# A change to a kernel

A Trainium2 kernel in Tile. Each change is traced through the code before it is run; then its result is given, and at the end why.

## The inputs

From the reference program:

~~~python
D_MODEL = 1024
BATCH = 1
SEQ = 512
DEPTH = 1
MLA_HEADS = 8
MLA_Q_LORA = 256
MLA_KV_LORA = 128
MLA_NOPE = 64
MLA_ROPE = 32
MLA_V = 64
MLA_QK = MLA_NOPE + MLA_ROPE
MLA_WIDTH = MLA_HEADS * MLA_V
ROPE_THETA = 10000.0
FOX_HEADS = 8
FOX_HEAD_DIM = 64
FOX_WIDTH = FOX_HEADS * FOX_HEAD_DIM
Q_BLOCK = 128
IN_SPLIT_SIZES = (MLA_Q_LORA, MLA_KV_LORA, MLA_ROPE, FOX_WIDTH, FOX_WIDTH, FOX_WIDTH, FOX_HEADS, D_MODEL, D_MODEL)
IN_COLS = MLA_Q_LORA + MLA_KV_LORA + MLA_ROPE + 3 * FOX_WIDTH + FOX_HEADS + 2 * D_MODEL
N_EXPERTS = 64
N_GROUPS = 8
TOPK_GROUPS = 4
TOP_K = 6
D_EXPERT = 256
D_SHARED = 256
ROUTED_SCALE = 2.5
EXPERT_BLOCK = 128
N_MOD = 6
NORM_EPS = 1e-6
NEG_INF = -1e30
kernel_name = 'adaln_mla_fox_gated_hybrid_moe'
_drawn_inputs = setup_inputs
def setup_inputs(seed: int = 0) -> dict:
    key = jax.random.key(seed)
    ks = jax.random.split(key, 25)
    L, D, E = DEPTH, D_MODEL, N_EXPERTS
    def gain(k, shape):
        return 1.0 + 0.02 * jax.random.normal(k, shape, jnp.float32)
    offset = jax.random.randint(ks[2], (BATCH, 1), 0, 1024, dtype=jnp.int32)
    return {
        'x': jax.random.normal(ks[0], (BATCH, SEQ, D), jnp.float32),
        'c': jax.random.normal(ks[1], (BATCH, D), jnp.float32),
        'positions': jnp.arange(SEQ, dtype=jnp.int32)[None, :] + offset,
        'w_mod': dense_init(ks[3], (L, D, N_MOD * D), D, 0.5),
        'b_mod': 0.02 * jax.random.normal(ks[4], (L, N_MOD * D), jnp.float32),
        'g_mix_norm': gain(ks[5], (L, D)),
        'w_in': dense_init(ks[6], (L, D, IN_COLS), D),
        'b_forget': 1.0 + 3.0 * jax.random.uniform(ks[7], (L, FOX_HEADS), jnp.float32),
        'g_q_lat': gain(ks[8], (L, MLA_Q_LORA)),
        'w_q_up': dense_init(ks[9], (L, MLA_Q_LORA, MLA_HEADS * MLA_QK), MLA_Q_LORA),
        'g_kv_lat': gain(ks[10], (L, MLA_KV_LORA)),
        'w_kv_up': dense_init(ks[11], (L, MLA_KV_LORA, MLA_HEADS * (MLA_NOPE + MLA_V)), MLA_KV_LORA),
        'w_o_mla': dense_init(ks[12], (L, MLA_WIDTH, D), MLA_WIDTH),
        'w_o_fox': dense_init(ks[13], (L, FOX_WIDTH, D), FOX_WIDTH),
        'w_out': dense_init(ks[14], (L, D, D), D),
        'g_ffn_norm': gain(ks[15], (L, D)),
        'w_router': dense_init(ks[16], (L, D, E), D),
        'b_router': 0.01 * jax.random.normal(ks[17], (L, E), jnp.float32),
        'w_exp_gate': dense_init(ks[18], (L, E, D, D_EXPERT), D),
        'w_exp_up': dense_init(ks[19], (L, E, D, D_EXPERT), D),
        'w_exp_down': dense_init(ks[20], (L, E, D_EXPERT, D), D_EXPERT),
        'w_sh_gate': dense_init(ks[21], (L, D, D_SHARED), D),
        'w_sh_up': dense_init(ks[22], (L, D, D_SHARED), D),
        'w_sh_down': dense_init(ks[23], (L, D_SHARED, D), D_SHARED),
        'g_final': gain(ks[24], (D,)),
    }
def setup_inputs(seed=0):
    import zlib
    import numpy as np
    out = dict(_drawn_inputs(seed))
    spreads = {}
    factors = {'g_mix_norm': 3.602,
     'g_q_lat': 8.0,
     'g_kv_lat': 7.517,
     'g_final': 8.437,
     'g_ffn_norm': 2.889}
    for name, (base, spread) in spreads.items():
        noise = np.random.default_rng([zlib.crc32(name.encode()), seed]).standard_normal(out[name].shape)
        drawn = base * np.exp(spread * noise) if base else spread * noise
        out[name] = __import__('jax').numpy.asarray(drawn.astype(out[name].dtype))
    for name, factor in factors.items():
        out[name] = (out[name] * factor).astype(out[name].dtype)
    return out
~~~

## The kernel

This version passes the check below. Parts that the changes do not touch are left out, as marked.

~~~python
import math
from contextlib import ExitStack
import numpy as np
import concourse.bass as bass
import concourse.tile as tile
from concourse import mybir
from concourse.bass import ds
F32 = mybir.dt.float32
F32R = mybir.dt.float32r
BF = mybir.dt.bfloat16
I32 = mybir.dt.int32
I16 = mybir.dt.int16
U32 = mybir.dt.uint32
AF = mybir.ActivationFunctionType
ALU = mybir.AluOpType
AX = mybir.AxisListType
PSUM = bass.MemoryType.PSUM
DRAM = bass.MemoryType.DRAM
D = 1024
S = 512
NT = S // 128
KD = D // 128
EPS = 1e-6
NEG = -1e30
MAGIC = 12582912.0
MAN, WB, LASTM = ["DVE", "Pool", "Activation"], 1, 1
WARM = 11, 26, 10
FILL = (3, 3, 4, 2, 2, 1)
SEEDED, LAG = 2, 2
GUB, KS, DLAG = 2, 4, 2
TG, NB, WIDE, NORD = 2, 2, 256, (0, 1)
SE = 1, 0, 3
PUSH, PUSH2 = (0, 1, 4), (0, 0, 2, 1)
EARLY = 1
SPL = (4, 7)
HOLD = 0
HREST = (1, 2, 3)
FOL = 1
SEQ = (((2, 3), ()), ((3, 3), ["n0"]), ((2, 2), ()), ((3, 2), ["s0", "n1", "r0"]), ((2, 1), ()), ((3, 1), ["s1", "p0", "r1"]),
       ((2, 0), ()), ((3, 0), ["n2", "n3", "c0", "p1", "s2", "s3", "c1", "r2", "p2", "c2", "r3", "h0", "p3", "c3"]))
SEQ = [(p, [(t[0], int(t[1])) for t in todo]) for p, todo in SEQ]
PW = {0: 3, 1: 3}
CHM, SOB, SOC = 0, 2, 2
ENTRY = "e1 g1 s0 s1 f0 u1 s2 s3 f1 s4 s5 s6 s7 s8 d1 e3 g3 u3"
BYACT, HALVES = 1, 2
MODS, GST, MODE = 2, 8, ["vvvvvvvv"] * 4
E0 = 4
UNITS = [3] * E0 + [4] + [3] * 10 + [2] * 41 + [1] * 8
def make_layout():
    small = [r for r in range(E0, 64) if UNITS[r] == 1]
    big = [r for r in range(E0, 64) if UNITS[r] > 2]
    mid = [r for r in range(E0, 64) if UNITS[r] == 2]
    head = [r for e in range(E0) for r in (e, small.pop(0))]
    spread = []
    for group in (big, mid):
        spread += [((i + 0.5) / len(group), r) for i, r in enumerate(group)]
    ranks = head + [r for _, r in sorted(spread)] + small
    layout, at = [], 0
    for r in ranks:
        pieces, left = [], UNITS[r]
        while left:
            n = min(left, 4 - at % 4)
            pieces.append((at // 4, at % 4, n, UNITS[r] - left))
            at, left = at + n, left - n
        layout.append((r, pieces))
    assert at % 4 == 0
    return layout, at // 4
LAYOUT, TILES = make_layout()
def two_pi_parts():
    rest, parts = 2.0 * math.pi, []
    for _ in range(3):
        e = math.floor(math.log2(rest)) - 7
        q = math.floor(rest / 2.0 ** e) * 2.0 ** e
        parts.append(q)
        rest -= q
    return parts + [rest]
def build(ctx, tc, a, out, dbg=None):
    nc = tc.nc
    V, A, G, PE, SP = nc.vector, nc.scalar, nc.gpsimd, nc.tensor, nc.sync
    f = lambda ap: ap.bitcast(F32)
    def dump(name, ap):
        if dbg is not None and name in dbg:
            SP.dma_start(dbg[name], ap)
    def pool(name, bufs=1, stack=ctx, **kw):
        if kw.get("space") is not DRAM:
            kw["reuse_waits"] = "tile"
        return stack.enter_context(tc.tile_pool(name=name, bufs=bufs, **kw))
    const = pool("const")
    dram = pool("dram", space=DRAM)
    ident = const.tile([128, 128], F32, name="ident")
    G.memset(ident, 1.0)
    G.affine_select(ident, ident, [[1, 128]], ALU.is_equal, 0.0, base=0, channel_multiplier=-1)
    ones = const.tile([128, 128], F32, name="ones")
    G.memset(ones, 1.0)
    mh = const.tile([128, 4], F32, name="mh")
    G.memset(mh, -0.5)
    modd = dram.tile([6 * D], F32, name="modd")
    w_mod, w_in = a["w_mod"][0], a["w_in"][0]
    gst = ExitStack()
    gp = pool("gp", 1, stack=gst)
    identb = gp.tile([128, 128], BF, name="identb")
    V.tensor_copy(identb, ident)
    tri = gp.tile([128, 128], BF, name="tri")
    G.memset(tri, 0.0)
    G.affine_select(tri, tri, [[-1, 128]], ALU.is_ge, NEG, base=0, channel_multiplier=1)
    gates = [[gp.tile([128, S], F32, name=f"gate{j}{b}") for b in range(KD)] for j in range(2)]
    p1 = ExitStack()
    hpool = pool("hpool", stack=p1, side="right")
    hH = hpool.tile([128, KD, S], F32R, name="hH")
    hL = hpool.tile([128, KD, S], F32R, name="hL")
    cs = hpool.tile([128, 8, 32], F32, name="cs")
    wpool = pool("wpool", 2, stack=p1, side="right")
    ps = ExitStack()
    mm_p = pool("mm_p", 3, stack=ps, space=PSUM)
    tr_p = pool("tr_p", 2, stack=ps, space=PSUM)
    s_p = pool("s_p", 2, stack=ps, space=PSUM)
    o_p = pool("o_p", 1, stack=ps, space=PSUM)
    idle = o_p.tile([128, S], F32, name="idle", tag="oc")
    def warm(n):
        for _ in range(n):
            PE.matmul(idle[:, 0:128], ident, ident, start=True, stop=True)
    warm(WARM[0])
    def mm3(o, l, r, start, stop):
        PE.matmul(o, l[0], r[0], start=start, stop=False)
        PE.matmul(o, l[1], r[0], start=False, stop=False)
        return PE.matmul(o, l[0], r[1], start=False, stop=stop)
    def split(H, L, src, he, le):
        if he is A:
            A.copy(H, src)
        else:
            he.tensor_copy(H, src)
        return le.tensor_tensor(L, src, f(H), ALU.subtract)
    wiv = w_in.rearrange("(k p) n -> p k n", p=128)
    wmv = w_mod.rearrange("(p k) n -> p k n", k=8)
    xr = a["x"][0].rearrange("(i p) d -> p i d", p=128)
    lst = ExitStack()
    wup = pool("wup", 1, stack=lst)
    def up_weights():
        wq = wup.tile([128, 2, 8, 96], F32, name="wq")
        SP.dma_start(wq, a["w_q_up"][0].rearrange("(k p) (h c) -> p k h c", p=128, c=96))
        wqH = wup.tile([128, 2, 8, 128], F32R, name="wqH")
        wqL = wup.tile([128, 2, 8, 128], F32R, name="wqL")
        for k in range(2):
            nH = lambda t: t[:, k, 0:4].rearrange("p a (b c) -> p (a b) c", c=64)
            rH = lambda t: t[:, k, 4:6].rearrange("p a (b c) -> p (a b) c", c=32)
            s0 = lambda t: t[:, k, 6:8].rearrange("p a (b c) -> p (a b) c", c=32)[:, :, 0:16]
            s1 = lambda t: t[:, k, 6:8].rearrange("p a (b c) -> p (a b) c", c=32)[:, :, 16:32]
            for sel, src in ((nH, wq[:, k, :, 0:64]), (rH, wq[:, k, :, 64:96]),
                             (s0, wq[:, k, :, 80:96]), (s1, wq[:, k, :, 64:80])):
                split(sel(wqH), sel(wqL), src, A, G)
        wk = wup.tile([128, 8, 128], F32, name="wk")
        SP.dma_start(wk, a["w_kv_up"][0].rearrange("p (h c) -> p h c", c=128))
        wkH = wup.tile([128, 2, 8, 64], F32R, name="wkH")
        wkL = wup.tile([128, 2, 8, 64], F32R, name="wkL")
        for j in range(2):
            split(wkH[:, j], wkL[:, j], wk[:, :, j * 64:(j + 1) * 64], A, G)
        return wqH, wqL, wkH, wkL
    cosT, sinT, ang, posi = gates[1][4:8]
    def rope_tables():
        ropec = const.tile([128, 2], F32, name="ropec")
        SP.dma_start(ropec, a["rope_c"])
        SP.dma_start(posi.bitcast(I32), bass.AP(tensor=a["positions"].tensor, offset=a["positions"].offset,
                                                ap=[[0, 128], [1, S]]))
        V.tensor_copy(ang, posi.bitcast(I32))
        V.tensor_scalar(ang, ang, ropec[:, 0:1], None, op0=ALU.mult)
        V.tensor_scalar(cosT, ang, 1.0 / (2.0 * math.pi), MAGIC, op0=ALU.mult, op1=ALU.add)
        yield
        V.tensor_scalar(cosT, cosT, MAGIC, None, op0=ALU.subtract)
        for n, c in enumerate(two_pi_parts()):
            V.scalar_tensor_tensor(ang, cosT, -c, ang, op0=ALU.mult, op1=ALU.add)
            if n % 2:
                yield
        V.tensor_scalar(ang, ang, 3.1415925, -3.1415925, op0=ALU.min, op1=ALU.max)
        A.activation(sinT, ang, AF.Sin, scale=ropec[:, 1:2])
        A.activation(cosT, ang, AF.Sin, scale=0.5)
        yield
        V.tensor_tensor(cosT, cosT, cosT, ALU.mult)
        V.tensor_scalar(cosT, cosT, -2.0, 1.0, op0=ALU.mult, op1=ALU.add)
        yield
    with ExitStack() as st:
        px = pool("px", 1, stack=st)
        crow = px.tile([128, 8], F32, name="crow")
        SP.dma_start(crow, a["c"].rearrange("o (p k) -> (o p) k", p=128))
        vec = px.tile([24, 128], F32, name="vec", tag="mk", bufs=2)
        SP.dma_start(vec[0:16], a["b_mod"][:, 0:2 * D].rearrange("o (r c) -> (o r) c", c=128))
        SP.dma_start(vec[16:24], a["g_mix_norm"].rearrange("o (r c) -> (o r) c", c=128))
        x = px.tile([128, NT, D], F32, name="x")
        wA = px.tile([128, KD, S], F32, name="wA")
        G.memset(wA[:, :, 456:512], 0.0)
        wG = wpool.tile([128, KD, 256], F32, name="wG", tag="raw")
        def load_k(k):
            w = px.tile([128, 8, 256], F32, name="wm", bufs=3)
            SP.dma_start(w[:, :, 0:128], wmv[:, :, k * 128:(k + 1) * 128])
            SP.dma_start(w[:, :, 128:256], wmv[:, :, D + k * 128:D + (k + 1) * 128])
            if k == 0:
                for i in range(NT):
                    SP.dma_start(x[:, i], xr[:, i])
                SP.dma_start(wA[:, :, 416:432], wiv[:, :, 400:416])
                SP.dma_start(wA[:, :, 432:448], wiv[:, :, 384:400])
                SP.dma_start(wA[:, :, 448:456], wiv[:, :, 1952:1960])
            SP.dma_start(wA[:, k, 0:416], wiv[:, k, 0:416])
            SP.dma_start(wG[:, k], wiv[:, k, 1960:2216])
            return w
        wm = [load_k(0), load_k(1)]
        ce = px.tile([128, 8], F32, name="ce")
        A.activation(ce, crow, AF.Exp, scale=-1.0)
        V.tensor_scalar(ce, ce, 1.0, None, op0=ALU.add)
        V.reciprocal(ce, ce)
        V.tensor_tensor(ce, ce, crow, ALU.mult)
        V.tensor_copy(cs, ce[:, :, None].to_broadcast([128, 8, 32]))
        sel4 = px.tile([128, 1], F32, name="sel4")
        V.tensor_reduce(sel4, ident[:, 0:128:32], AX.X, ALU.add)
        vps = tr_p.tile([128, S], F32, name="vps", tag="tr")
        PE.transpose(vps[:, 0:24], vec, ident[0:24, 0:24])
        vcol = px.tile([128, 24], F32, name="vcol")
        V.tensor_copy(vcol[:, 0:8], vps[:, 0:8])
        V.tensor_scalar(vcol[:, 8:16], vps[:, 8:16], 1.0, None, op0=ALU.add)
        V.tensor_copy(vcol[:, 16:24], vps[:, 16:24])
        heads = [mm_p.tile([128, S], F32, name=f"hd{j}", tag="mm") for j in range(3)]
        heads += [s_p.tile([128, S], F32, name=f"hd{j}", tag="s") for j in range(3, 5)]
        heads += [idle]
        ab = px.tile([128, 8, 2], F32, name="ab")
        mks, wks = {}, {}
        def mod_k(k):
            mp = tr_p.tile([128, S], F32, name="mp", tag="tr")
            for r in range(8):
                g = r % 4
                PE.matmul(mp[g * 32:(g + 1) * 32, 0:256], cs[:, r], wm[k][:, r], start=(r < 4), stop=(r >= 4))
            mks[k] = px.tile([128, 256], F32, name="mk", tag="mk", bufs=2)
            (A.copy if k else V.tensor_copy)(mks[k], mp[:, 0:256])
        def shift_k(k):
            mk = mks.pop(k)
            cp = tr_p.tile([128, S], F32, name="cp", tag="tr")
            for j in range(2):
                PE.matmul(cp[:, j:j + 1], mk[:, j * 128:(j + 1) * 128], sel4, start=True, stop=True)
            V.tensor_tensor(ab[:, k, 0:1], cp[:, 0:1], vcol[:, k:k + 1], ALU.add)
            V.tensor_scalar(ab[:, k, 1:2], cp[:, 1:2], vcol[:, 8 + k:9 + k], vcol[:, 16 + k:17 + k],
                            op0=ALU.add, op1=ALU.mult)
        def hidden_k(k):
            if k:
                shift_k(k)
            tp = tr_p.tile([128, S], F32, name="tp", tag="tr")
            for i in range(NT):
                PE.transpose(tp[:, i * 128:(i + 1) * 128], x[:, i, k * 128:(k + 1) * 128], ident)
            if k == 0:
                warm(WARM[2])
            h = wpool.tile([128, S], F32, name="h", tag="t2")
            V.tensor_scalar(h, tp, ab[:, k, 1:2], ab[:, k, 0:1], op0=ALU.mult, op1=ALU.add)
            split(hH[:, k], hL[:, k], h, A, V)
        def weights_k(k):
            H = px.tile([128, 768], F32R, name="wkH", bufs=2)
            L = px.tile([128, 768], F32R, name="wkL", tag="wkL", bufs=2)
            split(H[:, 0:512], L[:, 0:512], wA[:, k], A, V)
            split(H[:, 512:768], L[:, 512:768], wG[:, k], A, G)
            wks[k] = H, L
        def heads_k(k, js):
            H, L = wks[k]
            for j in js:
                c = slice(j * 128, (j + 1) * 128)
                mm3(heads[j], (H[:, c], L[:, c]), (hH[:, k], hL[:, k]), k == 0, k == KD - 1)
# ... lines 261 to 266 left out
        ssq = px.tile([128, NT], F32, name="ssq")
        rstd = px.tile([128, NT], F32, name="rstd")
        for i in range(NT):
            sq = px.tile([128, D], BF, name="sq", tag="wkL", bufs=2)
# ... lines 271 to 299 left out
    def w_chunk(c0, n=256):
        w = wpool.tile([128, KD, n], F32, name="w", tag="raw")
        SP.dma_start(w, wiv[:, :, c0:c0 + n])
        return w
    def w_split(src):
        H = wpool.tile([128, KD, 128], F32R, name="wH", tag="wH")
        L = wpool.tile([128, KD, 128], F32R, name="wL", tag="wL")
        split(H, L, src, A, V)
        return H, L
    def proj(W):
        o = mm_p.tile([128, S], F32, name="o", tag="mm")
        for k in range(KD):
            mm3(o, (W[0][:, k], W[1][:, k]), (hH[:, k], hL[:, k]), k == 0, k == KD - 1)
        return o
    def mod_steps():
        def close(q, ms):
            bm = wpool.tile([64, S], F32, name="bm", tag="t2")
# ... lines 317 to 319 left out
            if q == 4:
                gf = wpool.tile([64, S], F32, name="gf", tag="t2")
# ... lines 322 to 325 left out
            mp = mm_p.tile([128, S], F32, name="mp", tag="mm")
# ... lines 327 to 334 left out
        for q in range(2, 6):
            ms = modp.tile([128, D], F32, name="ms")
            for k in range(8):
                w = modp.tile([128, D], F32, name="w", bufs=3)
# ... lines 339 to 357 left out
    qT = mla.tile([96, 8, S], F32, name="qT")
    kT = mla.tile([96, 8, S], F32, name="kT")
    vm = mla.tile([128, NT, S], F32, name="vm")
    lat = pool("lat", 1, stack=lst)
    def gate_steps(tag):
        for j in range(2):
            for b in range(2 - 2 * j, KD):
                if b % 2 == 0:
                    wg = w_chunk(1960 + j * D + b * 128)
                W = w_split(wg[:, :, b % 2 * 128:b % 2 * 128 + 128])
                o = tag[0].tile([128, S], F32, name="o", tag=tag[1])
# ... lines 369 to 376 left out
    def fill(n):
        for _ in range(n):
            next(gate_iter, None)
    gq = const.tile([128, 2], F32, name="gq")
    SP.dma_start(gq, a["g_q_lat"].rearrange("o (k p) -> p (o k)", p=128))
    V.tensor_scalar(gq, gq, 1.0 / math.sqrt(96.0), None, op0=ALU.mult)
    gkv = const.tile([128, 1], F32, name="gkv")
    SP.dma_start(gkv, a["g_kv_lat"].rearrange("o p -> p o"))
    rf = lat.tile([128, S], F32, name="rf")
    sq = [lat.tile([128, S], F32, name=f"sq{j}") for j in range(3)]
# ... lines 387 to 394 left out
    ssum = tr_p.tile([128, S], F32, name="ssum", tag="tr")
    var = lat.tile([128, 2, 2 * NT], F32, name="var")
# ... lines 397 to 405 left out
    for m, (srcs, gain) in enumerate((([q0, q1], gq), ([kv0], gkv))):
        rs = tr_p.tile([128, S], F32, name="rs", tag="tr")
# ... lines 408 to 410 left out
        rsb = lat.tile([128, S], F32, name=f"rs{m}")
        A.copy(rsb, rs)
        for j, src in enumerate(srcs):
            y = sq[2 * m + j]
            H = lat.tile([128, S], F32R, name=f"nH{m}{j}")
            L = lat.tile([128, S], F32R, name=f"nL{m}{j}")
# ... lines 417 to 421 left out
    kp1 = wpool.tile([32, S], F32, name="kp1", tag="t2")
    kp2 = wpool.tile([32, S], F32, name="kp2", tag="t2")
# ... lines 424 to 428 left out
    def up_q(b):
        o = mm_p.tile([128, S], F32, name="o", tag="mm")
        for k in range(2):
            mm3(o, (wqH[:, k, b], wqL[:, k, b]), normed[k], k == 0, k == 1)
        return o
    for g in range(2):
        oa = up_q(4 + g)
        ob = up_q(6 + g)
        t1 = wpool.tile([128, S], F32, name="t1", tag="t2")
        t2 = wpool.tile([128, S], F32, name="t2", tag="t2")
# ... lines 439 to 444 left out
        for b in range(2 * g, 2 * g + 2):
# ... lines 446 to 448 left out
            o = mm_p.tile([128, S], F32, name="o", tag="mm")
# ... lines 450 to 453 left out
    for i in range(NT):
        o = mm_p.tile([128, S], F32, name="o", tag="mm")
# ... lines 456 to 462 left out
    bf = const.tile([128, 1], F32, name="bf")
    SP.dma_start(bf[64:72], a["b_forget"].rearrange("o h -> h o"))
    fg = lat.tile([128, S], F32, name="fg")
    fe = lat.tile([128, S], F32, name="fe")
# ... lines 467 to 474 left out
    cumF = lat.tile([128, S], F32, name="cumF")
    V.tensor_tensor_scan(cumF[fr], fe[fr], fg[fr], 0.0, ALU.mult, ALU.add)
    cumd = dram.tile([8, 6, S], F32R, name="cumd")
    cums = [lat.tile([128, S], F32R, name=f"cum{j}", tag=f"n{'HL'[j % 2]}0{j // 2}") for j in range(4)]
# ... lines 479 to 490 left out
    omH = omp.tile([128, 4, S], F32R, name="omH")
    omL = omp.tile([128, 4, S], F32R, name="omL")
    def attention(logits, v, oH, oL, att):
        for b in range(4):
            PT = {}
            for h in (2 * b, 2 * b + 1):
                P = []
                for i in range(NT):
                    n = (i + 1) * 128
                    sp = s_p.tile([128, S], F32, name="sp", tag="s")
# ... lines 501 to 503 left out
                    nm = att.tile([128, 3], F32, name="nm", tag="nm", bufs=6)
                    V.tensor_reduce(nm[:, 0:1], sp[:, :n], AX.X, ALU.max, negate=True)
                    p = att.tile([128, n], F32, name="p", tag=f"p{i}", bufs=1 if i == NT - 1 else 2)
# ... lines 507 to 510 left out
                for j in range(NT):
                    tp = tr_p.tile([128, S], F32, name="tp", tag="tr")
# ... lines 513 to 515 left out
                    pt = att.tile([128, m], F32, name="pt", tag=f"pt{j}", bufs=2)
# ... lines 517 to 521 left out
            oc = o_p.tile([128, S], F32, name="oc", tag="oc")
# ... lines 523 to 537 left out
    def mod_fill():
        for _ in range(MODS):
            next(steps, None)
    fst = ExitStack()
    fox = pool("fox", 1, stack=fst)
    qHL, kHH, qHd, kLd = (fox.tile([128, 8, S], F32R, name=n) for n in ("qHL", "kHH", "qHd", "kLd"))
    vf = fox.tile([128, NT, S], F32, name="vf")
# ... lines 545 to 566 left out
    for b in range(4):
# ... lines 568 to 571 left out
        vT = wpool.tile([128, S], F32, name="vT", tag="t2")
        A.copy(vT, o)
        tp = tr_p.tile([128, S], F32, name="tp", tag="tr")
# ... lines 575 to 583 left out
    def push():
        if late:
            late.pop(0)()
    def load_gu(slot, e, parts=1):
        gu = slots[slot][0].tile([128, 2, KD, 256], F32, name="gu", tag=f"gu{slot}")
        for k in range(0, KD, KD // parts):
            for j, src in enumerate((wegv, weuv)):
                v = src[e].rearrange("o (p k) f -> (o p) k f", k=KD)
                SP.dma_start(gu[:, j, k:k + KD // parts], v[:, k:k + KD // parts])
        return gu
    def load_dn(slot, e):
        dn = slots[slot][1].tile([128, 2, D], F32, name="dn", tag=f"dn{slot}")
        SP.dma_start(dn, wedv[e].rearrange("o (p j) n -> (o p) j n", j=2))
        return dn
    def load_expert(slot, e, parts=1, now=True):
        gu = slots[slot][0].tile([128, 2, KD, 256], F32, name="gu", tag=f"gu{slot}")
        dn = slots[slot][1].tile([128, 2, D], F32, name="dn", tag=f"dn{slot}")
# ... lines 601 to 611 left out
        for to, src in moves:
# ... lines 613 to 619 left out
    of = slots[1][0].tile([128, 2, 4, S], F32R, name="of", tag="gu1")
# ... lines 621 to 624 left out
    def branch_raw(wo, j, b):
        raw[j, b] = wo.tile([128, 4, 128], F32, name="w", tag="raw")
        SP.dma_start(raw[j, b], wov[j][:, :, b * 128:b * 128 + 128])
    def branch_split(wo, j, b, he=A):
        wH = wo.tile([128, 4, 128], F32R, name="wH", tag="wH")
        wL = wo.tile([128, 4, 128], F32R, name="wL", tag="wL")
        split(wH, wL, raw[j, b], he, G)
        return wH, wL
# ... lines 633 to 636 left out
    first_raw = slots[1][1].tile([128, 4, 4, 128], F32, name="first_raw", tag="dn1")
    shared = load_expert(0, None)
    gfe = wo.tile([128, D], F32, name="gfe", bufs=1)
# ... lines 640 to 646 left out
    def branch(wo, j, b, oH, oL):
        if (j, b) not in raw:
            branch_raw(wo, j, b)
        wH, wL = parts.pop((j, b), None) or branch_split(wo, j, b)
        o = mm_p.tile([128, S], F32, name="o", tag="mm")
        for k in range(4):
            mm3(o, (wH[:, k], wL[:, k]), (oH[:, k], oL[:, k]), k == 0, k == 3)
        V.scalar_tensor_tensor(gates[j][b], gates[j][b], 1.0, o, op0=ALU.add, op1=ALU.mult)
    for b in range(EARLY):
        branch(wo, 0, b, omH, omL)
    def fox_logits(h):
        r = slice(0, 128 if h % 2 else 68)
        return [(qHL[:, h], kHH[:, h]), (qHd[r, h], kLd[r, h])]
# ... lines 660 to 670 left out
    mg = [wpb.tile([128, 2, KD, 256], F32R, name="mg0", tag="gu3")]
    mg = [(mg[0][:, 0], mg[0][:, 1]),
          [wpb.tile([128, KD, 256], F32R, name=f"mg1{t}", tag=t) for t in ("dn4", "dn5")]]
    wraw = wpb.tile([128, KD, 256], F32, name="wraw", tag="dn3")
    def out_raw(c):
        for h in (slice(0, 4), slice(4, 8)):
            SP.dma_start(wraw[:, h], owv[:, h, c * 256:c * 256 + 256])
    def out_split(c):
        w = slots[4 + c % 2][0].tile([128, 2, KD, 256], F32R, name="wo", tag=f"gu{4 + c % 2}")
        for h in (slice(0, 4), slice(4, 8)):
            split(w[:, 0, h], w[:, 1, h], wraw[:, h], A, V)
        return w[:, 0], w[:, 1]
# ... lines 683 to 704 left out
    NE, STRIDE, FAR = 64, 640, 1 << 20
    keep = pool("keep")
    acc = keep.tile([128, NT, D], F32, name="acc")
    gfb = gmb = keep.tile([128, D], F32, name="gmb")
    ab2 = keep.tile([128, 2, KD], F32, name="ab2")
    hs = keep.tile([128, 2, S], F32, name="hs")
    tb = keep.tile([128, TILES + 1, 2], I32, name="tb")
    h2d = dram.tile([S, D], F32, name="h2d")
# ... lines 713 to 715 left out
    h2T = np_.tile([128, KD, S], F32, name="h2T")
    st2 = np_.tile([128, 2, NT], F32, name="st2")
    bc = lambda ap, n=D: bass.AP(tensor=ap.tensor, offset=ap.offset, ap=[[0, 128], [1, n]])
    wr = rt.tile([128, KD, NE], F32, name="wr")
    brow = rt.tile([128, NE], F32, name="brow")
    iota_e = rt.tile([128, NE], F32, name="iota_e")
    G.iota(iota_e, pattern=[[1, NE]], base=0, channel_multiplier=0, allow_small_or_imprecise_dtypes=True)
    low8 = rt.tile([128, 8, 8], I32, name="low8")
    G.memset(low8, 1)
    G.affine_select(low8, low8, [[1, 8], [-1, 8]], ALU.is_gt, 0, base=0, channel_multiplier=0)
    onesb = rt.tile([128, 128], BF, name="onesb")
    G.memset(onesb, 1.0)
    before = rt.tile([128, 128], BF, name="before")
    G.affine_select(before, onesb, [[1, 128]], ALU.is_gt, 0.0, base=0, channel_multiplier=-1)
    ecol = rt.tile([128, 1], F32, name="ecol")
    G.iota(ecol, pattern=[[0, 1]], base=0, channel_multiplier=1, allow_small_or_imprecise_dtypes=True)
    tokid = rt.tile([128, NT], I32, name="tokid")
    G.iota(tokid, pattern=[[128, NT]], base=0, channel_multiplier=1)
    pays = [rt.tile([128, 6, 2], I32, name=f"pay{i}") for i in range(NT)]
    for i in range(NT):
        G.tensor_copy(pays[i][:, :, 0], tokid[:, i:i + 1].to_broadcast([128, 6]))
    pairs = rt.tile([128, NE], F32, name="pairs")
    G.tensor_tensor(pairs, ident[:, 0:NE], ident[:, NE:2 * NE], ALU.add)
    sel = rt.tile([128, NT, NE], BF, name="sel")
    table = dram.tile([NE * STRIDE, 2], I32, name="table")
    empty = rt.tile([128, 64, 2], I32, name="empty")
# ... lines 742 to 769 left out
    def follow(second, first):
        tc.add_manual_dep(second.ins, first.ins.name, mybir.DependencyInfo(
            mybir.DependencyClass.NoSync, mybir.DependencyReason.DATA), reason="the order on the engine")
    def out_proj(i, c, W):
        t = slice(i % 2 * 128, i % 2 * 128 + 128)
        mH, mL = mg[i // 2]
        n = slice(c * 256, c * 256 + 256)
        o = mm_p.tile([128, S], F32, name="o", tag="mm")
        for k in range(KD):
            last[0] = mm3(o[:, :256], (mH[:, k, t], mL[:, k, t]), (W[0][:, k], W[1][:, k]), k == 0, k == KD - 1)
        tt = np2.tile([128, 256], F32, name="tt")
        V.tensor_tensor(tt, o[:, :256], gmb[:, n], ALU.mult)
        (G if i < 2 else V).tensor_tensor(acc[:, i, n], acc[:, i, n], tt, ALU.add)
    def modulate(eng, out, src, k):
        if eng is A:
            A.activation(out, src, AF.Identity, bias=ab2[:, 1, k:k + 1], scale=ab2[:, 0, k:k + 1])
        else:
            V.tensor_scalar(out, src, ab2[:, 0, k:k + 1], ab2[:, 1, k:k + 1], op0=ALU.mult, op1=ALU.add)
    def norm2(i):
        t = slice(i * 128, (i + 1) * 128)
        h2p = np2.tile([128, KD, 128], F32, name="h2p", bufs=2)
# ... lines 791 to 796 left out
        for g in range(2):
            tp = tr_p.tile([128, S], F32, name="tp", tag="tr")
# ... lines 799 to 802 left out
    r_ = lambda shape, dt, name: rt.tile(shape, dt, name=name)
    scores, picks, places, pows = {}, {}, {}, {}
    def score(i):
        t = slice(i * 128, (i + 1) * 128)
        lg = mm_p.tile([128, S], F32, name="lg", tag="mm")
# ... lines 808 to 810 left out
        lgT = rt.tile([128, 128], F32, name="lgT")
        A.copy(lgT, lg[:, :128])
        lg = mm_p.tile([128, S], F32, name="lg", tag="mm")
        PE.matmul(lg[:, :NE], lgT, pairs, start=True, stop=True)
        sc = rt.tile([128, NE], F32, name="sc", bufs=2)
        A.activation(sc, lg[:, :NE], AF.Exp, scale=-1.0)
        scores[i] = sc
    def route(i):
# ... lines 819 to 838 left out
        chm = rt.tile([128, 8, 8], F32, name="chm")
# ... lines 840 to 846 left out
        ixf = rt.tile([128, 8], F32, name="ixf", bufs=2)
        V.tensor_copy(ixf, ix)
        oh = rt.tile([128, 6, NE], BF, name="oh", bufs=2)
# ... lines 850 to 863 left out
    def place(i):
        oh, ixf, pay = picks.pop(i)
        pos = mm_p.tile([128, S], F32, name="pos", tag="mm")
# ... lines 867 to 877 left out
        adr = rt.tile([128, 6], I32, name=f"adr{i}")
        V.scalar_tensor_tensor(adr, ixf[:, 0:6], float(STRIDE), g6[:, 1], op0=ALU.mult, op1=ALU.add)
        places[i] = adr, pay
    def scatter(i):
        adr, pay = places.pop(i)
        for j in range(6):
            d = G.indirect_dma_start(out=table, out_offset=bass.IndirectOffsetOnAxis(ap=adr[:, j:j + 1], axis=0),
                                     in_=pay[:, j], in_offset=None)
            if i in PW:
                follow(d, pows[PW[i]])
            for e in scat:
                tc.declare_no_dep(d.ins, e.ins, reason="every entry has its own row")
            scat.append(d)
    wsg, wsd = shared
    def shared_in(g, blocks=range(2)):
        t = slice(g * 256, g * 256 + 256)
        for b in blocks:
            og = s_p.tile([128, S], F32, name="og", tag="s")
            ou = s_p.tile([128, S], F32, name="ou", tag="s")
# ... lines 897 to 905 left out
    def shared_out(rows):
        for i in rows:
            for n in range(2):
                o = mo_p.tile([128, S], F32, name="so", tag="y")
                for b in range(2):
                    PE.matmul(o, hs[:, b, i * 128:(i + 1) * 128], wsd[:, b, n * 512:(n + 1) * 512],
                              start=(b == 0), stop=(b == 1))
                c = slice(n * 512, n * 512 + 512)
                V.tensor_tensor(acc[:, i, c], acc[:, i, c], o, ALU.add)
# ... lines 915 to 927 left out
    krow = rt.tile([128, NE], F32, name="krow")
    V.tensor_scalar(krow, iota_e, -1.0, float(NE - 1), op0=ALU.mult, op1=ALU.add)
    V.tensor_scalar(krow[:, 0:E0], krow[:, 0:E0], 1e6, None, op0=ALU.add)
    kcol = rt.tile([128, 1], F32, name="kcol")
    G.tensor_scalar(kcol, ecol, -1.0, float(NE - 1), op0=ALU.mult, op1=ALU.add)
    G.tensor_scalar(kcol[0:E0], kcol[0:E0], 1e6, None, op0=ALU.add)
    cr = mm_p.tile([128, S], F32, name="cr", tag="mm")
    cc = mm_p.tile([128, S], F32, name="cc", tag="mm")
# ... lines 936 to 939 left out
    cnt = rt.tile([NE, 4], F32, name="cnt")
    rowk = rt.tile([128, NE], F32, name="rowk")
# ... lines 942 to 944 left out
    cmpk = rt.tile([NE, NE], F32, name="cmpk")
    V.scalar_tensor_tensor(cmpk, rowk[0:NE], cnt[:, 1:2], ones[0:NE, 0:NE], op0=ALU.is_gt, op1=ALU.mult,
                           accum_out=cnt[:, 2:3])
    ohr = rt.tile([NE, NE], F32, name="ohr")
    V.tensor_scalar(ohr, iota_e[0:NE], cnt[:, 2:3], None, op0=ALU.is_equal)
    pm = mm_p.tile([128, S], F32, name="pm", tag="mm")
    PE.matmul(pm[0:1, :NE], ecol[0:NE], ohr, start=True, stop=True)
    sched = keep.tile([1, 2, NE], I32, name="sched")
    V.tensor_copy(sched[:, 0], pm[0:1, :NE])
    V.tensor_scalar(sched[:, 1], pm[0:1, :NE], float(STRIDE), None, op0=ALU.mult)
    ovr = rt.tile([NE, 8], F32, name="ovr")
    ov2 = rt.tile([NE, 2, NE], F32, name="ov2")
# ... lines 957 to 966 left out
    nbb = rt.tile([NE, 1], BF, name="nbb")
    V.tensor_copy(nbb, ovr[:, 2:3])
    ob = mm_p.tile([128, S], F32, name="ob", tag="mm")
# ... lines 970 to 978 left out
    om = mm_p.tile([128, S], F32, name="om", tag="mm")
    PE.matmul(om[0:1, 0:NE], ecol[0:NE], ov2[:, 0], start=True, stop=True)
    om2 = mm_p.tile([128, S], F32, name="om2", tag="mm")
    PE.matmul(om2[0:1, 0:NE], ones[0:NE, 0:1], ov2[:, 1], start=True, stop=True)
    om3 = mm_p.tile([128, S], F32, name="om3", tag="mm")
    PE.matmul(om3[0:1, 0:1], ones[0:NE, 0:1], ovr[:, 2:3], start=True, stop=True)
    over = keep.tile([1, 2, NE], I32, name="over")
    nover = keep.tile([1, 1], I32, name="nover")
# ... lines 987 to 1000 left out
    xg = [work.tile([128, D], F32, name=f"xg{j}") for j in range(2)] + [hs.rearrange("p b t -> p (b t)")]
    for j in range(2):
        G.memset(xg[j], 0.0)
    iota_t = work.tile([128, S], I16, name="iota_t")
# ... lines 1005 to 1008 left out
    def load_slots(q):
        rank, pieces = LAYOUT[q]
        o = rank * STRIDE if rank < E0 else SP.value_load(sched[0:1, 1, rank:rank + 1], min_val=0,
                                                          max_val=(NE - 1) * STRIDE)
        for T, u, n, r in pieces:
            src = table[o + r * 32:o + (r + n) * 32] if rank < E0 else table[ds(o + r * 32, n * 32)]
            SP.dma_start(tb[u * 32:(u + n) * 32, T], src)
    tail = [q for q, (_, pieces) in enumerate(LAYOUT) if pieces[-1][0] == TILES - 1]
    def get_expert(q):
        if q not in WT:
            rank = LAYOUT[q][0]
            e = ds(SP.value_load(sched[0:1, 0, rank:rank + 1], min_val=0, max_val=NE - 1), 1)
            where[q] = free.pop(0)
            WT[q] = [load_gu(where[q], e, 2 if q == NE - 1 else 1), None]
            late.append((q, e))
            while len(late) > DLAG and late[0][0] not in tail:
                next_dn()
        return WT[q]
    def next_dn():
        q, e = late.pop(0)
        WT[q][1] = load_dn(where[q], e)
    def fetch(T, x):
        G.indirect_dma_start(out=x, out_offset=None, in_=h2d,
                             in_offset=bass.IndirectOffsetOnAxis(ap=tb[:, T, 0:1], axis=0),
                             bounds_check=S - 1, oob_is_err=False)
        tokf = work.tile([128, 1], F32, name="tokf", bufs=6)
        G.tensor_copy(tokf, tb[:, T, 0:1])
        return tokf
    def turn(x, xT, parts=range(2)):
        for g in parts:
            tp = mo_p.tile([128, S], F32, name="tp", tag="tr")
            for k in range(4):
                PE.transpose(tp[:, k * 128:(k + 1) * 128], x[:, (g * 4 + k) * 128:(g * 4 + k + 1) * 128], ident)
            for k in range(4):
                modulate(V if g else A, xT[:, g * 4 + k], tp[:, k * 128:(k + 1) * 128], g * 4 + k)
    def new_xT():
        return work.tile([128, KD, 128], F32, name="xT")
    def first(groups, xT, ks=range(KD), gu=None):
        if gu is None:
            gu = mo_p.tile([128, S], F32, name="gu", tag="gu", bufs=GUB)
        for part in groups:
            for k in ks:
                for lo, n, (w, _) in part:
                    last[0] = PE.matmul(gu[lo:lo + n], xT[:, k, lo:lo + n], w[:, :, k], start=(k == 0),
                                        stop=(k == KD - 1))
        return gu,
    def hide(gu):
        hid = work.tile([128, 256], F32, name="hid")
        A.activation(hid, gu[:, 0:256], AF.Silu)
        V.tensor_tensor(hid, hid, gu[:, 256:512], ALU.mult)
        return hid
    def turn_hidden(hid):
        tp = mo_p.tile([128, S], F32, name="tp", tag="ht", bufs=1)
        hv = hid.rearrange("p (f j) -> p j f", j=2)
        for j in range(2):
            PE.transpose(tp[:, j * 128:(j + 1) * 128], hv[:, j], ident)
        hT = work.tile([128, 2, 128], F32, name="hT")
        A.copy(hT, tp[:, 0:256].rearrange("p (j t) -> p j t", j=2))
        return hT
    def spread(tokf):
        oht = work.tile([128, S], F32R, name="oht", bufs=2)
        V.tensor_scalar(oht, iota_t, tokf, None, op0=ALU.is_equal)
        yH = work.tile([128, D], F32R, name="yH", bufs=2)
        yL = work.tile([128, D], F32R, name="yL", bufs=2)
        return oht, yH, yL
    def expert_out(n, T, ents, hT, state, wide=512):
        _, yH, yL = state
        c = slice(n * 512, n * 512 + 512)
        y = mo_p.tile([128, S], F32, name="y", tag="y")
        for j in range(2):
            for lo, m, (_, w) in ents:
                last[0] = PE.matmul(y[lo:lo + m], hT[:, j, lo:lo + m], w[:, j, c], start=(j == 0), stop=(j == 1))
        ys = work.tile([128, S], F32, name="ys")
        blocks = [slice(b, b + wide) for b in range(0, 512, wide)]
        for b in blocks:
            V.scalar_tensor_tensor(ys[:, b], y[:, b], f(tb[:, T, 1:2]), gfb[:, c][:, b], op0=ALU.mult, op1=ALU.mult)
        return [split(yH[:, c][:, b], yL[:, c][:, b], ys[:, b], A, V) for b in blocks]
# ... lines 1086 to 1100 left out
    def combine(state, rows=range(NT), tags=(("cb", 1), ("y", 2), ("y", 2)), cols=(slice(0, 512), slice(512, 1024))):
        at = 0
        for c in cols:
            for i in rows:
                tag, bufs = tags[at % len(tags)]
                at += 1
                o = mo_p.tile([128, S], F32, name="o", tag=tag, bufs=bufs)
                for q, (oht, yH, yL) in enumerate(state):
                    m = PE.matmul(o, oht[:, i * 128:(i + 1) * 128], yH[:, c], start=(q == 0), stop=False)
                    PE.matmul(o, oht[:, i * 128:(i + 1) * 128], yL[:, c], start=False, stop=(q == len(state) - 1))
                d = V.tensor_tensor(acc[:, i, c], acc[:, i, c], o, ALU.add)
        return m, d
# ... lines 1113 to 1132 left out
    for step, q in ((t[0], int(t[1])) for t in ENTRY.split()):
# ... lines 1134 to 1137 left out
        elif step == "e":
            where[q], rank = free.pop(0), LAYOUT[q][0]
            e = ds(SP.value_load(sched[0:1, 0, rank:rank + 1], min_val=0, max_val=NE - 1), 1)
            gu = slots[where[q]][0].tile([128, 2, KD, 256], F32, name="gu", tag=f"gu{where[q]}")
# ... lines 1142 to 1150 left out
    def turn_next(T, parts):
        if parts[0] == 0:
            todo[T] = tile_ents(T), new_xT()
        turn(xg[T % 3], todo[T][1], parts)
        if parts[-1] == 1 and T + 3 < TILES:
            toks[T + 3] = fetch(T + 3, xg[T % 3])
# ... lines 1157 to 1167 left out
    for T in range(TILES - 1):
# ... lines 1169 to 1173 left out
        if ahead:
            gu, = first([todo[T + 1][0]], todo[T + 1][1], range(KS))
        box = []
        def rest():
            if ahead:
                first([todo[T + 1][0]], todo[T + 1][1], range(KS, KD), gu)
                box.append(hide(gu))
            if more:
                turn_next(T + 2, (0,))
            if pair:
                combine(pair)
# ... lines 1185 to 1187 left out
        if T == TILES - 4:
            SP.dma_start(gfin[0:1], a["g_final"].rearrange("(o n) -> o n", o=1))
            for c in halves:
                o = mo_p.tile([128, S], F32, name="gfo", tag="y")
# ... lines 1192 to 1194 left out
    T = TILES - 1
    ents, xT = todo.pop(T)
    late_dn = []
    for q, e in late:
        WT[q][1] = slots[where[q]][1].tile([128, 2, D], F32, name="dn", tag=f"dn{where[q]}")
        late_dn.append((WT[q][1], wedv[e].rearrange("o (p j) n -> (o p) j n", j=2)))
    for c in halves:
        for to, src in late_dn:
            SP.dma_start(to[:, :, c], src[:, :, c])
    order.__exit__(None, None, None)
    fs = work.tile([128, 2, NT], F32, name="fs")
    outr = out[0].rearrange("(i p) d -> p i d", p=128)
    groups = [ents[i:i + TG] for i in range(0, len(ents), TG)]
    hid = hide(*first(groups, xT))
    sums = []
    def seed(n):
        for _ in range(n):
            i = len(sums)
            tag, bufs = (("tr", 2), ("tr", 2), ("cb", 1), ("gu", GUB))[i]
            sums.append(mo_p.tile([128, S], F32, name="fo", tag=tag, bufs=bufs))
            follow(PE.matmul(sums[i], ident, acc[:, i, halves[1]], start=True, stop=False), last[0])
# ... lines 1216 to 1222 left out
    outs += [work.tile([128, D], F32, name="yo", tag=tag, bufs=n) for tag, n in (("xT", 1), ("yH", 2))]
    def square(i, n, src):
        return A.activation(outs[i][:, halves[n]], src, AF.Square, scale=1.0 / 32.0, accum_out=fs[:, n, i:i + 1])
    for i in range(NT):
        if i == NB:
            lows = expert_out(1, T, ents, hT, state, WIDE)
        m, d = combine([state], [i], ((("ht", 1), ("gu", GUB), ("ht", 1), ("y", 2))[i],), halves[:1])
        if i < NB:
            square(i, 0, acc[:, i, halves[0]])
        else:
# ... lines 1233 to 1235 left out
    for i in range(NT):
        t, c = slice(i * 128, (i + 1) * 128), halves[1]
        PE.matmul(sums[i], oht[:, t], yH[:, c], start=False, stop=False)
        PE.matmul(sums[i], oht[:, t], yL[:, c], start=False, stop=True)
        if i >= NB:
            square(i, 0, acc[:, i, halves[0]])
        sq = square(i, 1, sums[i])
        G.tensor_scalar(fs[:, 0, i:i + 1], fs[:, 0, i:i + 1], fs[:, 1, i:i + 1], EPS, op0=ALU.add, op1=ALU.add)
        G.tensor_tensor(fs[:, 1, i:i + 1], fs[:, 0, i:i + 1], mh[:, 0:1], ALU.pow)
    for i in range(NT):
        for n in NORD:
            src = sums[i] if n else acc[:, i, halves[0]]
            V.scalar_tensor_tensor(outs[i][:, halves[n]], src, fs[:, 1, i:i + 1], gfin[:, halves[n]], op0=ALU.mult,
# ... lines 1249 to 1252 left out
    def finish_more(state):
        ys = [xg[(TILES - 1) % 3], xg[(TILES - 2) % 3]]
        ys += [work.tile([128, D], F32, name="yo", tag=tag, bufs=n) for tag, n in (("xT", 1), ("yH", 2))]
        def scale(i):
            A.activation(ys[i], acc[:, i], AF.Square, accum_out=fs[:, 0, i:i + 1])
            G.tensor_scalar(fs[:, 0, i:i + 1], fs[:, 0, i:i + 1], 1.0 / D, EPS, op0=ALU.mult, op1=ALU.add)
            G.tensor_tensor(fs[:, 1, i:i + 1], fs[:, 0, i:i + 1], mh[:, 0:1], ALU.pow)
        def store(i):
            V.scalar_tensor_tensor(ys[i], acc[:, i], fs[:, 1, i:i + 1], gfin, op0=ALU.mult, op1=ALU.mult)
            SP.dma_start(outr[:, i], ys[i])
# ... lines 1263 to 1279 left out
_INS = ['x', 'c', 'positions', 'w_mod', 'b_mod', 'g_mix_norm', 'w_in', 'b_forget', 'g_q_lat', 'w_q_up', 'g_kv_lat',
        'w_kv_up', 'w_o_mla', 'w_o_fox', 'w_out', 'g_ffn_norm', 'w_router', 'b_router', 'w_exp_gate', 'w_exp_up',
        'w_exp_down', 'w_sh_gate', 'w_sh_up', 'w_sh_down', 'g_final']
def shape_constants():
    inv = np.power(np.float32(10000.0), -np.arange(16, dtype=np.float32) / np.float32(16)).astype(np.float32)
    r = np.arange(128)
    rope = np.stack([inv[r % 16], np.where(r % 32 < 16, -1.0, 1.0)], axis=1).astype(np.float32)
    return {"rope_c": rope}
def make(arrays, dbg=None):
    import concourse.bacc as _bacc
    nc = _bacc.Bacc("TRN2", target_bir_lowering=False, num_devices=1)
    args = {}
    for name, v in arrays.items():
        args[name] = nc.dram_tensor(f"in_{name}_dram", v.shape, mybir.dt.from_np(v.dtype), kind="ExternalInput").ap()
    out = nc.dram_tensor("out_0_dram", (1, S, D), F32, kind="ExternalOutput").ap()
    dbg = {k: nc.dram_tensor(f"dbg_{k}", s, d, kind="ExternalOutput").ap() for k, (s, d) in (dbg or {}).items()}
    with tile.TileContext(nc) as tc:
        with ExitStack() as ctx:
            build(ctx, tc, args, out, dbg)
    return nc
def kernel(**inputs):
    from concourse.bass_utils import run_bass_kernel_spmd as _run
    arrays = {n: np.ascontiguousarray(inputs[n]) for n in _INS}
    arrays.update(shape_constants())
    nc = make(arrays)
    r = _run(nc, [{f"in_{n}_dram": v for n, v in arrays.items()}], core_ids=[0])
    return r.results[0]["out_0_dram"]
~~~

## The check

Each version is built for the chip and then run in the instruction-level simulator with its race detector on. The run must end, and the outputs must be finite and agree with the reference within bounds. A version can fail by a data race, a semaphore race, a deadlock, NaN or inf, wrong values, a read of memory that it has not written, or a refusal by the build. The simulator fills memory that was never written with NaN and refuses most reads of bytes that still belong to an earlier tile. Tile gives a tile its slot at its first write; tiles of one tag take their slots in the order in which the code first writes them, while other ready work may be reordered; a deadlock over slots is found when the kernel is built.

## Change 1, to the kernel above

~~~diff
--- before.py
+++ after.py
@@ -28,7 +28,7 @@
 FILL = (3, 3, 4, 2, 2, 1)
 SEEDED, LAG = 2, 2
 GUB, KS, DLAG = 2, 4, 2
-TG, NB, WIDE, NORD = 2, 2, 256, (0, 1)
+TG, NB, WIDE, NORD = 2, 4, 256, (0, 1)
 SE = 1, 0, 3
 PUSH, PUSH2 = (0, 1, 4), (0, 0, 2, 1)
 EARLY = 1
~~~

### Trace

1. The diff has one hunk. `TG, NB, WIDE, NORD = 2, 2, 256, (0, 1)` becomes `2, 4, 256, (0, 1)`, so only NB changes, from 2 to 4. In the printed lines NB is read three times, all after the last tile's hidden activations: `if i == NB:` and `if i < NB:` in the first closing loop, and `if i >= NB:` in the second. What it touches: the tiles `yH`, `yL` (pool `work`, two buffers), `outs`, `fs`, and PSUM tags "y", "ht", "gu". No shape changes.

2. The first closing loop is `for i in range(NT)`, with `NT = S // 128` = 512 // 128 = 4, so i takes 0, 1, 2, 3.
 - Before, NB = 2: trip 2 met `i == NB` and ran `lows = expert_out(1, T, ents, hT, state, WIDE)` ahead of its combine. Trips 0 and 1 took the `square(i, 0, ...)` arm, and trips 2 and 3 the else arm.
 - After, NB = 4: `i == 4` is false on all four trips, and every trip takes the square arm. The else arm (lines 1233 to 1235, left out) is dead.
 So the printed `expert_out(1, ...)` call is never traced.

3. What did that call write? In `expert_out`, n = 1 gives `c = slice(512, 1024)`. With WIDE = 256 the blocks are [0,256) and [256,512). Each runs `split(yH[:, c][:, b], yL[:, c][:, b], ys[:, b], A, V)`. These write columns 512 to 1023 of `yH` and `yL`, by ScalarE and VectorE. An n = 0 call would cover only columns 0 to 511.

4. Who reads those columns? In the first loop, `combine([state], [i], ..., halves[:1])` takes only the first half, so trips 0 to 3 read columns 0 to 511 and are unaffected. In the second loop, `c = halves[1]` and the lines are `PE.matmul(sums[i], oht[:, t], yH[:, c], start=False, stop=False)` and the same with `yL[:, c]`, for i = 0 to 3. All eight matmuls read columns 512 to 1023 of the last tile's `yH` and `yL`. `halves` is defined in an unprinted place, but `seed` uses `acc[:, i, halves[1]]` for the same second half of D, and `outs[i][:, halves[n]]` covers both halves.

5. Could another line write the upper half? `spread` only allocates: `yH = work.tile([128, D], F32R, name="yH", bufs=2)` with no memset, and writes only `oht`. Lines 1216 to 1222 are left out; they probably hold the n = 0 call, and they are not guessed at. The printed loop carries an explicit n = 1 call, which would be redundant if those lines already made one. On the printed lines, the writer is gone and no other appears.

6. What do the bytes hold? The tag has two slots, rotated across tiles, so the slot taken by the last `yH` at its first write was an earlier tile's `yH`, whose upper half remains there. The new tile owns the slot but has not written columns 512 to 1023. The matmul therefore reads bytes still belonging to the earlier tile, which the simulator refuses. Had the slot been fresh, the bytes would be NaN from unwritten memory, and the read is still of unwritten data.

7. Could the missing name `lows` fail first, at build? Its visible definition is gone, and its uses are not printed. The else arm is the natural place and is dead. Lines 1249 to 1252 are unseen, so this stays open and unsupported.

8. Does the moved `square(i, 0, ...)` introduce a deadlock? For i = 3 it now first writes `outs[3]`, tag "yH", before the second loop reads the last `yH`. With two slots, it needs the slot of the tile before the last. The last state stays in its own slot, and the first loop's combine uses `[state]` alone. `outs[2]` uses tag "xT", and the last `xT` is read in `hide(*first(groups, xT))`, already traced. No cycle through the last tile's readers is visible.

9. Are `fs[:, 0, i]` values still written before use? The square now runs for all i in the first loop, ahead of `G.tensor_scalar(fs[:, 0, i:i + 1], ...)`; the skipped `if i >= NB` arm loses nothing.

10. Weighing: the removed producer of `yH[:, 512:1024]` and `yL[:, 512:1024]` is certain on every schedule, and the slot and `fs` questions show no fault. The run is expected to stop at the first second-half matmul into `sums[0]`, with a read of data never written under that tile. A build error over `lows` is a lesser possibility.

Verdict before the run: it reads memory that it has not written, or goes out of bounds (chance of passing: 3 in 100).

### Result

The version read memory that it had not written, or went out of bounds.

~~~text
RuntimeError: Attempt to read data for sbuf tensor yH_9664 (id: 1060) accessed memory that's potentially conflicting with
  - yH_9465 (line 1071, 
~~~

## Trying a fix

Steps 2 to 6 found it: `yH_9664` is the last tile's `yH`, and the message is cut after `yH_9465`, the earlier tile; 1071 is that tile's line. The repair must run `expert_out(1, ...)` before the second loop when NB reaches NT.

~~~diff
--- before.py
+++ after.py
@@ -1234,4 +1234,6 @@
             follow(d, lows[-1])
     oht, yH, yL = state
+    if NB >= NT:
+        lows = expert_out(1, T, ents, hT, state, WIDE)
     for i in range(NT):
         t, c = slice(i * 128, (i + 1) * 128), halves[1]
~~~

The call writes columns 512 to 1023 of both `yH` and `yL` before the eight second-half matmuls, and NB stays 4. Its PSUM tile of tag "y" follows the one of the fourth `combine`, which is released by its `tensor_tensor`. The failing version already built with the early squares, so `outs` and `sums` got slots. The skipped else arm is the remaining risk; its unprinted lines likely only order instructions. Chance of passing: 88 in 100.

The patched version passed the check.

The run confirms that calling `expert_out(1, ...)` between the two closing loops cures the fault; the patched version was not run on a chip. NB stays 4, so the call follows all four first-half combines and gives up its former place between the second and third. Both arms for `i >= NB` stay dead. The forecast guessed at the left-out else arm. The context of the patch prints its last line, `follow(d, lows[-1])`, which orders one instruction behind another; line 1233 stays unprinted, and of it the pass shows only that the check does not need it.

## Why change 1 failed

The deciding rule is the check's own: most reads of bytes that still belong to an earlier tile are refused, this matmul's read of `yH` included. `spread` allocates `yH` and `yL` and fills neither, and of the printed lines only `expert_out` gives them data. Before the change, NB = 2 was met on trip 2, ahead of the second loop, and both halves were written.

A chip would be harmed too (not run): the code would multiply stale data into the second half of the output, and the squares of `sums[i]` enter `fs[:, 1, i:i + 1]`, which scales both halves.

The trace in hindsight. The decision came in steps 2 to 5, and step 6 named the earlier tile's slot, which the message confirms.

Step 2 counted lines 1233 to 1235 as the else arm. The patch's context shows that line 1235 is `oht, yH, yL = state`, which stands after the loop and still runs.

Step 7's doubt over `lows` is settled: the context shows its use, `follow(d, lows[-1])`, in the dead arm, the build went through and the failure came in the run. Step 5 rested partly on left-out lines in supposing that an n = 0 call stands there, as did step 8 in placing `outs[2]` and `outs[3]`. Since a deadlock over slots is found when the kernel is built, the finished build also bears out step 8's finding of no deadlock. The patched version passed with the early squares kept, which agrees with steps 8 and 9. The results do not settle which matmul came first, since step 10's `sums[0]` is not in the message.

To carry over. When a constant selects the loop trip on which a producer runs, check that the value is still among the trips. If it is not, list every later reader of what that call wrote.
